# A change to a kernel

A Trainium2 kernel in raw Bass. Each change is traced through the code before it is run; then its result is given, and at the end why.

## The inputs

From the reference program:

~~~python
D_MODEL = 2048
BATCH = 1
SEQ = 512
DEPTH = 1
HEAD_DIM = 128
N_FOX_HEADS = 8
N_NSA_HEADS = 8
N_NSA_KV_HEADS = 2
NSA_GROUP = N_NSA_HEADS // N_NSA_KV_HEADS
FOX_WIDTH = N_FOX_HEADS * HEAD_DIM
NSA_WIDTH = N_NSA_HEADS * HEAD_DIM
NSA_KV_WIDTH = N_NSA_KV_HEADS * HEAD_DIM
MIX_WIDTH = FOX_WIDTH + NSA_WIDTH
N_BRANCH = 3
CMP_BLOCK = 32
CMP_STRIDE = 16
SEL_BLOCK = 64
N_SEL = 8
WINDOW = 512
Q_BLOCK = 128
N_BUCKETS = 32
MAX_DISTANCE = 128
D_FF = -(-(8 * D_MODEL) // (3 * 256)) * 256
N_MOD = 6
IN_SPLITS = (FOX_WIDTH, FOX_WIDTH, FOX_WIDTH, N_FOX_HEADS, NSA_WIDTH,
             N_BRANCH * NSA_KV_WIDTH, N_BRANCH * NSA_KV_WIDTH, N_BRANCH * N_NSA_HEADS)
IN_WIDTH = 3 * FOX_WIDTH + N_FOX_HEADS + NSA_WIDTH + 2 * N_BRANCH * NSA_KV_WIDTH + N_BRANCH * N_NSA_HEADS
SCALE = HEAD_DIM ** -0.5
EPS = 1e-6
NEG = -1e30
FORCE = 1e6
kernel_name = 'hymba_fox_nsa_adaln_block'
_drawn_inputs = setup_inputs
def setup_inputs(seed: int = 0) -> dict:
    key = jax.random.key(seed)
    ks = jax.random.split(key, 20)
    nrm = lambda k, shape, sc: jax.random.normal(k, shape, jnp.float32) * sc
    gain = lambda k, shape: 1.0 + 0.02 * jax.random.normal(k, shape, jnp.float32)
    return {
        'x': nrm(ks[0], (BATCH, SEQ, D_MODEL), 1.0),
        'c': nrm(ks[1], (BATCH, D_MODEL), 1.0),
        'ada_w': nrm(ks[2], (DEPTH, D_MODEL, N_MOD * D_MODEL), 0.02),
        'ada_b': nrm(ks[3], (DEPTH, N_MOD * D_MODEL), 0.02),
        'norm1_gain': gain(ks[4], (DEPTH, D_MODEL)),
        'norm2_gain': gain(ks[5], (DEPTH, D_MODEL)),
        'w_in': nrm(ks[6], (DEPTH, D_MODEL, IN_WIDTH), D_MODEL ** -0.5),
        'fox_f_bias': jax.random.uniform(ks[7], (DEPTH, N_FOX_HEADS), jnp.float32, 1.0, 4.0),
        'fox_q_gain': gain(ks[8], (DEPTH, HEAD_DIM)),
        'fox_k_gain': gain(ks[9], (DEPTH, HEAD_DIM)),
        'nsa_q_gain': gain(ks[10], (DEPTH, HEAD_DIM)),
        'nsa_k_gain': gain(ks[11], (DEPTH, N_BRANCH, HEAD_DIM)),
        'nsa_cmp_pos': nrm(ks[12], (DEPTH, 2, CMP_BLOCK, HEAD_DIM), 0.1),
        'nsa_cmp_w1': nrm(ks[13], (DEPTH, 2, CMP_BLOCK * HEAD_DIM, HEAD_DIM), (CMP_BLOCK * HEAD_DIM) ** -0.5),
        'nsa_cmp_w2': nrm(ks[14], (DEPTH, 2, HEAD_DIM, HEAD_DIM), HEAD_DIM ** -0.5),
        'rel_bias': nrm(ks[15], (N_BUCKETS, N_NSA_HEADS), 0.1),
        'mix_out_gain': gain(ks[16], (DEPTH, MIX_WIDTH)),
        'w_out': nrm(ks[17], (DEPTH, MIX_WIDTH, D_MODEL), MIX_WIDTH ** -0.5),
        'ffn_w_gate': nrm(ks[18], (DEPTH, D_MODEL, D_FF), D_MODEL ** -0.5),
        'ffn_w_up': nrm(jax.random.fold_in(ks[18], 1), (DEPTH, D_MODEL, D_FF), D_MODEL ** -0.5),
        'ffn_w_down': nrm(ks[19], (DEPTH, D_FF, D_MODEL), D_FF ** -0.5),
    }
def setup_inputs(seed=0):
    import zlib
    import numpy as np
    out = dict(_drawn_inputs(seed))
    spreads = {}
    factors = {'norm1_gain': 7.249,
     'norm2_gain': 4.745,
     'fox_q_gain': 8.0,
     'fox_k_gain': 8.0,
     'nsa_q_gain': 8.0,
     'nsa_k_gain': 8.0,
     'rel_bias': 6.188,
     'mix_out_gain': 5.473}
    for name, (base, spread) in spreads.items():
        noise = np.random.default_rng([zlib.crc32(name.encode()), seed]).standard_normal(out[name].shape)
        drawn = base * np.exp(spread * noise) if base else spread * noise
        out[name] = jnp.asarray(drawn.astype(out[name].dtype))
    for name, factor in factors.items():
        out[name] = (out[name] * factor).astype(out[name].dtype)
    return out
~~~

## The kernel

This version passes the check below. Parts that the changes do not touch are left out, as marked.

~~~python
from contextlib import ExitStack
import numpy as np
import concourse.bass as bass
from concourse import mybir
F32 = mybir.dt.float32
F32R = mybir.dt.float32r
BF16 = mybir.dt.bfloat16
ALU = mybir.AluOpType
ACT = mybir.ActivationFunctionType
AX = mybir.AxisListType
P = 128
S = 512
ST = S // P
D = 2048
KT = D // P
NH = 8
DFF = 5632
NBUCKET, MAXDIST = 32, 128
CB, CS = 32, 16
NCMP = (S - CB) // CS + 1
# ... lines 21 to 27 left out
CK = 2
CW = 512
NSTAGE, NW = 4, 2
GCH = KT // CK
G_OUT, G_FF = 11, 15
NFB = DFF // CW
NREV, NFWD = 640, 992
R_C, R_N1, R_N2, R_MIX, R_FQ, R_FK, R_NQ, R_NK = 0, 16, 32, 48, 64, 65, 66, 67
NPAR = 70
# ... lines 37 to 42 left out
def ada_plan():
    plan = {}
    for groups, first in ((range(0, 6), 0), (range(6, 11), ADA_STEPS // 2)):
# ... lines 46 to 50 left out
def hybrid_layer(nc, A, out):
    with ExitStack() as ctx:
        base = (nc.sbuf_base + 63) // 64 * 64
        RH, RQ = base, base + 65536
        RW = RQ + 57344
        RX = RW + 32768
        RM = RX + 32768
        def at(name, shape, dt, offset):
            return nc.alloc_sbuf_tensor_at(name, shape, dt, offset=offset)
        def sem(name):
            return ctx.enter_context(nc.semaphore(name))
        hhi = at("hhi", [P, KT, S], F32R, RH)
        hlo = at("hlo", [P, KT, S], F32R, RH + 32768)
# ... lines 64 to 73 stand in the diff
        wsmall_lo = at("wsmall_lo", [P, KT, NSMALL], F32R, RQ + 51200)
        fl = at("fl", [NSMALL, S], F32, RQ + 53248)
        fl2 = at("fl2", [NSMALL, S], F32, RQ + 55296)
        acc_sq = at("acc_sq", [P, D], F32, RQ)
        fq = at("fq", [P, NH, S], F32, RQ)
        fk = at("fk", [P, NH, S], F32, RQ + 16384)
        fv = at("fv", [P, ST, 2 * CW], F32, RQ + 32768)
        nq = at("nq", [P, NH, S], F32, RQ + 16384)
# ... lines 82 to 87 left out
        ostage = at("ostage", [P, 2, ST, CW], F32, RQ + 32768)
# ... lines 89 to 101 left out
        ssn = at("ssn", [P, S], F32, RX + 2048)
# ... lines 103 to 119 left out
        par = small("par", [P, NPAR])
# ... lines 121 to 129 left out
        ones = small("ones", [P, P])
        identb = small("identb", [P, P], BF16)
        maskb = small("maskb", [P, P], BF16)
        eps = small("eps", [P, 1])
# ... lines 134 to 144 left out
        ssf = small("ssf", [P, S])
# ... lines 146 to 153 left out
        PS = ctx.enter_context(nc.psum_tensor("PS", [P, 8, S], F32))
# ... lines 155 to 168 left out
        gates_e, z_done, fexp, forget_ready, gates_ready, gates_pe, gates_nat = (sem(n) for n in (
# ... lines 170 to 172 left out
        w_hi, w_lo, w_used = sem("w_hi"), sem("w_lo"), sem("w_used")
        tile_done = sem("tile_done")
        bank_free = [sem(f"bank_free{b}") for b in range(8)]
        evac, sq_done, ss_pe, ln_done, r_done, norm_done = (sem(n) for n in (
            "evac", "sq_done", "ss_pe", "ln_done", "r_done", "norm_done"))
        ada_in = [sem(f"ada_in{b}") for b in range(3)]
        ada_acc = sem("ada_acc")
        sel_ready, ready_small = sem("sel_ready"), sem("ready_small")
        s_pe, s_max, s_exp, p_done, t_pe, t_act, t_dve, o_pe, o_sb, o_ssq, ss_acc = (sem(n) for n in (
            "scores_pe", "scores_max", "scores_exp", "probs_done", "transposed_pe", "transposed_act",
            "transposed_dve", "out_pe", "out_sb", "out_squared", "squares_summed"))
        rel_in, w1_in, unf, hid_pe, hid_exp, hid_done, kcv_pe, kc_copied, kc_sq, kc_ss, kc_r, kc_ready, vc_ready = (
            sem(n) for n in ("rel_in", "w1_in", "unfolded", "hid_pe", "hid_exp", "hid_done", "kcv_pe",
                             "kc_copied", "kc_squared", "kc_ss", "kc_r", "kc_ready", "vc_ready"))
        sc_pe, sc_sub, sc_exp, pc_done, pct_pe, pct_sb = (sem(n) for n in (
            "cmp_scores", "cmp_shifted", "cmp_exp", "cmp_probs", "cmp_transposed", "cmp_transposed_sb"))
        pv_done, ry_ln, rh_ln, kc_ln = (sem(n) for n in ("pv_done", "ry_ln", "rh_ln", "kc_ln"))
        flip_pe, flip_sb, cmpb_in = sem("flip_pe"), sem("flip_sb"), sem("cmpb_in")
        mod2_pe, mod2_done = sem("mod2_pe"), sem("mod2_done")
        y_full, y_hi, y_lo = sem("y_full"), sem("y_hi"), sem("y_lo")
        ssy_pe, ry_done = sem("ssy_pe"), sem("ry_done")
# ... lines 194 to 200 stand in the diff
        w_in_t = w_in.rearrange("(k p) n -> p k n", p=P)
        ada_t = A["ada_w"][0].rearrange("(k p) n -> k p n", p=P)
        def group_cols(g):
            if g < 4:
                return [(C_FQ + CW * g, CW)]
            if g < 6:
                return [(C_FV + CW * (g - 4), CW)]
            if g < 8:
                return [(C_NQ + CW * (g - 6), CW)]
# ... lines 210 to 215 left out
        NORMED = (0, 1, 2, 3, 6, 7, 8)
# ... lines 217 to 235 left out
        def uses(g):
            return 1 + g // 2
# ... lines 238 to 241 left out
        UF = NH
# ... lines 243 to 256 left out
        def _(sp):
# ... lines 258 to 283 left out
            def ada(a):
                if a >= 3:
                    sp.wait_ge(ada_acc, a - 2)
                comp, k, half = 2 + a // 32, a % 32 // 2, a % 2
                c0 = D * comp + 1024 * half
                sp.dma_start(ada_ring[:, a % 3, :], ada_t[k, :, c0:c0 + 1024]).then_inc(ada_in[a % 3], 16)
            def free_stage(c):
                if c >= NSTAGE:
                    sp.wait_ge(w_lo, c - NSTAGE + 1)
            def project_in(g):
# ... lines 294 to 299 stand in the diff
                            sp.dma_start(stage[:, c % NSTAGE, :, n0:n0 + n],
                                         w_in_t[:, CK * j:CK * j + CK, c0:c0 + n]).then_inc(landed[c % NSTAGE], 16)
                    else:
# ... lines 303 to 315 stand in the diff
            for h in range(NH):
                at_h = h * (NREV + NFWD)
                sp.dma_start(rel_rev[:, h, :], bass.AP(tensor=line_d.tensor, offset=at_h,
                                                       ap=[[1, P], [1, S]])).then_inc(rel_in, 16)
            sp.wait_ge(w_used, 11 * GCH)
            for h in range(NH):
                at_h = h * (NREV + NFWD) + NREV + S - 1 - (CB - 1) - CS * (NCMP - 1)
                sp.dma_start(cmp_bias[:, h, :], bass.AP(tensor=line_d.tensor, offset=at_h,
                                                        ap=[[CS, NCMP], [1, S]])).then_inc(cmpb_in, 16)
            for b in range(2):
                sp.dma_start(w1[b][:, :, :], A["nsa_cmp_w1"][0, b].rearrange("(j d) n -> d j n", d=P)).then_inc(w1_in, 16)
# ... lines 327 to 342 left out
            def columns(w, i, c):
                for j in range(GCH):
                    sp.wait_ge(w_lo, c + j - NSTAGE + 1)
                    sp.dma_start(stage[:, j % NSTAGE, :, :],
                                 w[:, CK * j:CK * j + CK, bass.ds(CW * i, CW)]).then_inc(stage_in[j % NSTAGE], 16)
            def rows_of_down(i, c):
                for j in range(GCH):
                    sp.wait_ge(w_lo, c + j - NSTAGE + 1)
                    c0 = CW * (j // 2)
                    sp.dma_start(stage[:, j % NSTAGE, :, :],
                                 down_w[:, bass.ds(4 * i + CK * (j % 2), CK), c0:c0 + CW]
                                 ).then_inc(stage_in[j % NSTAGE], 16)
            c = GCH * G_FF
            columns(gate_w, 0, c)
            with sp.Fori(0, NFB - 1) as i:
                at_i = c + GCH + 3 * GCH * i
                columns(up_w, i, at_i)
                columns(gate_w, i + 1, at_i + GCH)
                rows_of_down(i, at_i + 2 * GCH)
            last = c + GCH + 3 * GCH * (NFB - 1)
            columns(up_w, NFB - 1, last)
# ... lines 364 to 373 stand in the diff
            pe.wait_ge(consts, 1)
            pe.wait_ge(par_in, 11 * 16)
            tr(PS[:, 0, 0:NPAR], parn[:, :], ident[0:NPAR, 0:NPAR]).then_inc(par_t, 1)
            tr(PS[:, 1, 0:96], adabn[:, :], ident[0:96, 0:96]).then_inc(par_t, 1)
            tr(PS[:, 2, 0:2 * CB], cposn[:, :], ident[0:2 * CB, 0:2 * CB]).then_inc(par_t, 1)
            pe.wait_ge(x_in, 16 * ST)
# ... lines 380 to 415 left out
            def columns_tile(b, slot, kk, t, k, start, stop, rhi=None, rlo=None):
# ... lines 417 to 427 left out
            def gemm(c, first_bank, free, tile, chunks=GCH, mid=None, before=None):
                for j in range(chunks):
                    pe.wait_ge(w_lo, c + j + 1)
                    for t in range(4):
                        if j == 0:
                            pe.wait_ge(bank_free[first_bank + t], free)
                        for kk in range(CK):
                            k = CK * j + kk
                            if before is not None and t == 0:
                                before(k)
                            last = tile(first_bank + t, j % NW, kk, t, k, k == 0, k == CK * chunks - 1)
                        if j == chunks - 1 and t < 3:
                            last.then_inc(tile_done, 1)
                    last.then_inc(w_used, 1)
                    if mid is not None and j == 3:
                        mid()
# ... lines 444 to 448 left out
            def project_in(g):
                mid = (lambda: squares(g - 1)) if g - 1 in NORMED and g != 6 else None
                gemm(GCH * g, bank(g, 0), uses(g), tokens_tile if g in NATURAL else columns_tile, mid=mid)
# ... lines 452 to 494 left out
            def fox_scores(h):
                def bias(o, t, n):
                    mm(o, sel[:, h, :], cumb[:, 0:n], start=False, stop=False)
                    return mm(o[:, n - P:n], identb[:, :], maskb[:, :], start=False, stop=True)
                scores(h, lambda t: fq[:, h, P * t:P * (t + 1)], lambda n: fk[:, h, 0:n], bias)
            fox_scores(0)
            for h in range(NH):
                transposes(h)
                if h + 1 < NH:
                    fox_scores(h + 1)
# ... lines 505 to 517 stand in the diff
            pe.wait_ge(rel_in, 16 * NH)
            for h in range(NH):
                if h >= 3:
                    pe.wait_ge(flip_sb, h - 2)
                mm(PS[:, 4 + h % 3, :], flip[:, :], rel_rev[:, h, :], start=True, stop=True).then_inc(flip_pe, 1)
            pe.wait_ge(w1_in, 48)
            pe.wait_ge(unf, 2)
            for b in range(2):
                for j in range(CB):
# ... lines 527 to 530 left out
            mm(PS[:, 2, 0:2 * NCMP], w2[:, 0, :], hid[:, 0, :], start=True, stop=True).then_inc(kcv_pe, 1)
# ... lines 532 to 561 left out
            for h in range(NH):
                kv = h // 4
                for win in range(2):
                    u = UF + 2 * h + win
                    transposes(u)
                    if win == 0:
                        nsa_scores(h, 1)
                        cmp_scores(h)
                        if h >= 1:
                            pe.wait_ge(o_sb, UF + h)
                    else:
# ... lines 573 to 575 left out
                        for t in range(ST):
                            last = tr(PS[0:NCMP, 7, P * t:P * (t + 1)], probc[:, t, 0:NCMP], ident[:, :])
                        last.then_inc(pct_pe, 1)
# ... lines 579 to 591 stand in the diff
            pe.wait_ge(rh_done, 1)
            def down_tile(half):
                def tile(b, slot, kk, t, k, start, stop):
                    f = CK * half + kk
# ... lines 596 to 639 stand in the diff
            act.preload_act_table_set("natural_log_exp_and_others")
            act.wait_ge(consts, 1)
            act.wait_ge(x_in, 16 * ST)
            for t in range(ST):
                f(acc_sq[:, :], xnat[:, t, :], ACT.Square, accum_out=ssx[:, t:t + 1]).then_inc(act_s, 1)
                act.wait_ge(act_s, t + 1)
            f(rx[:, :], ssx[:, :], ACT.Ln, bias=eps[:, :], scale=1.0 / D).then_inc(act_s, 1)
            act.wait_ge(act_s, ST + 1)
            f(rx[:, :], rx[:, :], ACT.Exp, scale=-0.5).then_inc(rx_done, 1)
            act.wait_ge(par_done, 3)
            f(t16[:, :], par[:, R_C:R_C + KT], ACT.Exp, scale=-1.0).then_inc(exp_c, 1)
            for k in range(KT):
                act.wait_ge(xt_pe, k + 1)
                f(xt0[:, k, :], PS[:, k % 8, :], ACT.Copy).then_inc(xt_sb, 1)
# ... lines 654 to 666 left out
            def hi(c):
                if c // GCH == 9:
                    act.wait_ge(split_in[c % NSTAGE], 16 * (c % GCH // NSTAGE + 1))
                act.wait_ge(stage_in[c % NSTAGE], 16 * (c // NSTAGE + 1))
                if c >= NW:
                    act.wait_ge(w_used, c - NW + 1)
                f(whi[:, c % NW, :, :], stage[:, c % NSTAGE, :, :], ACT.Copy).then_inc(w_hi, 1)
            def hi_at(c, j):
                act.wait_ge(stage_in[j % NSTAGE], (c + j - j % NSTAGE) * 4 + 16)
                act.wait_ge(w_used, c + j - NW + 1)
                f(whi[:, j % NW, :, :], stage[:, j % NSTAGE, :, :], ACT.Copy).then_inc(w_hi, 1)
# ... lines 678 to 681 left out
            def norm_factors(g):
                for t in range(4):
# ... lines 684 to 686 left out
                        act.wait_ge(norm_done, n - 4)
                    b = bank(g, t)
                    f(rb[:, t, :], PS[:, b, :], ACT.Ln, bias=eps[:, :], scale=1.0 / P).then_inc(bank_free[b], 1)
# ... lines 690 to 699 stand in the diff
                act.wait_ge(h_full, k + 1)
                f(hhi[:, k, :], xt0[:, k, :], ACT.Copy).then_inc(h_hi, 1)
                if k == 3:
                    hi(0)
                    hi(1)
            act.wait_ge(small_pe, 1)
            f(fl2[:, :], PS[0:NSMALL, 6, :], ACT.Exp, scale=-1.0).then_inc(gates_e, 1)
            act.wait_ge(z_done, 1)
            f(fb[:, :], fb[:, :], ACT.Exp, scale=-1.0).then_inc(fexp, 1)
            act.wait_ge(fexp, 1)
            f(fb[:, :], fb[:, :], ACT.Ln, bias=ones[0:NH, 0:1]).then_inc(fexp, 1)
# ... lines 711 to 714 left out
            def exp_tiles(u, fox):
                for i, t in enumerate(TS):
# ... lines 717 to 719 left out
                    src = PS[:, b, c0:c0 + n] if fox else prob[:, p0:p0 + n]
                    f(prob[:, p0:p0 + n], src, ACT.Exp, bias=nmax[:, t:t + 1], scale=1.0 if fox else -1.0,
                      accum_out=psum_row[:, t:t + 1]).then_inc(s_exp, 1)
            def transposed_out(u):
                act.wait_ge(t_pe, 4 * (u + 1))
                if u >= 1:
                    act.wait_ge(pv_done, u)
                f(probT[:, 0:S], PS[:, 3, :], ACT.Copy).then_inc(t_act, 1)
            def head_out(n, dst):
                if n < UF:
                    act.wait_ge(pv_done, n + 1)
                else:
                    act.wait_ge(o_pe, n - UF + 1)
                f(dst, PS[:, 6, :], ACT.Copy)
# ... lines 734 to 742 stand in the diff
            for h in range(NH):
# ... lines 744 to 751 stand in the diff
                act.wait_ge(flip_pe, h + 1)
                f(rel[:, h, :], PS[:, 4 + h % 3, :], ACT.Copy).then_inc(flip_sb, 1)
            for b in range(2):
                act.wait_ge(hid_pe, b + 1)
                f(hid2[:, b, :], PS[:, b, 0:2 * NCMP], ACT.Exp, scale=-1.0).then_inc(hid_exp, 1)
            act.wait_ge(kcv_pe, 3)
            act.wait_ge(kc_copied, 1)
            f(hid2[:, 0, :], PS[:, 2, 0:2 * NCMP], ACT.Square).then_inc(kc_sq, 1)
            act.wait_ge(kc_ss, 1)
# ... lines 761 to 766 stand in the diff
                    u = UF + 2 * h + win
                    transposed_out(u)
                    if win == 0:
                        exp_tiles(u + 1, False)
                        act.wait_ge(sc_sub, h + 1)
                        f(probc[:, :, 0:NCMP], probc[:, :, 0:NCMP], ACT.Exp).then_inc(sc_exp, 1)
                    else:
                        if h + 1 < NH:
# ... lines 775 to 789 stand in the diff
                    act.wait_ge(bank_free[bank(g, t)], uses(g + 2))
# ... lines 791 to 798 stand in the diff
            c = GCH * G_FF
            hi(c)
            hi(c + 1)
            square_x1(G_FF - 1)
            act.wait_ge(ssh_pe, 1)
            f(ssf[:, :], PS[:, 0, :], ACT.Ln, bias=eps[:, :], scale=1.0 / D).then_inc(rh_ln, 1)
            act.wait_ge(rh_ln, 1)
            f(ssf[:, :], ssf[:, :], ACT.Exp, scale=-0.5).then_inc(rh_done, 1)
# ... lines 807 to 812 stand in the diff
                    f(silu_g[:, t, :], PS[:, 4 + t, :], ACT.Silu).then_inc(bank_free[4 + t], 1)
            def high_of_g(i):
# ... lines 815 to 822 stand in the diff
                for j in range(2, 3 * GCH + 2):
                    hi_at(at_i, j)
                    if j == GCH + 2:
                        high_of_g(i)
                    if j == 2 * GCH + 1:
                        silu_tiles(3 * (G_FF + 2) + 18 * i, at_i + 2 * GCH)
            n = NFB - 1
            at_n = c + GCH + 3 * GCH * n
            for j in range(2, 2 * GCH):
                hi(at_n + j)
# ... lines 833 to 843 stand in the diff
            own = [0]
            def then(ins):
                own[0] += 1
# ... lines 847 to 849 left out
            v.tensor_copy(par[:, :], PS[:, 0, 0:NPAR]).then_inc(par_done, 1)
            v.tensor_copy(adab[:, :], PS[:, 1, 0:96]).then_inc(par_done, 1)
            v.tensor_copy(cpos[:, :], PS[:, 2, 0:2 * CB]).then_inc(par_done, 1)
# ... lines 853 to 892 left out
            def lo(c):
                dve.wait_ge(w_hi, c + 1)
                v.tensor_tensor(wlo[:, c % NW, :, :], stage[:, c % NSTAGE, :, :], whi[:, c % NW, :, :].bitcast(F32),
                                ALU.subtract).then_inc(w_lo, 1)
# ... lines 897 to 900 left out
            def ada(a):
                k, half = a % 32 // 2, a % 2
                part = acc[:, a // 32 % 2, 1024 * half:1024 * (half + 1)]
                dve.wait_ge(ada_in[a % 3], 16 * (a // 3 + 1))
                src = ada_ring[:, a % 3, :]
                if k == 0:
                    v.tensor_scalar(part, src, silu_c[:, 0:1], None, ALU.mult).then_inc(ada_acc, 1)
                else:
                    dve.wait_ge(ada_acc, a - 1)
                    v.scalar_tensor_tensor(out=part, in0=src, scalar=silu_c[:, k:k + 1], in1=part,
                                           op0=ALU.mult, op1=ALU.add).then_inc(ada_acc, 1)
            def tiles_out(g):
                for t in range(4):
                    await_tile(dve, g, t)
                    if g in NORMED:
                        v.tensor_scalar(tile_of(g, t), PS[:, bank(g, t), :], gain_of(g, t), None,
                                        ALU.mult).then_inc(evac, 1)
                    else:
                        v.tensor_copy(tile_of(g, t), PS[:, bank(g, t), :]).then_inc(bank_free[bank(g, t)], 1)
            def normalise(g):
# ... lines 921 to 926 stand in the diff
                    for a in plan[g, j]:
                        ada(a)
                    if g not in (0, 6) and j == 1:
                        tiles_out(g - 1)
                    if g - 1 in NORMED and j == 6:
                        normalise(g - 1)
            lo(0)
            for a in plan[0, 0]:
                ada(a)
# ... lines 936 to 940 left out
            dve.sem_inc(bank_free[6], 1)
# ... lines 942 to 968 left out
            def score_tile(u, i, h):
# ... lines 970 to 973 left out
                src = PS[:, b, c0:c0 + n]
                if u < UF:
                    v.tensor_reduce(nmax[:, t:t + 1], src, AX.X, ALU.max, negate=True).then_inc(s_max, 1)
                else:
                    p0 = P_SB[t]
                    v.tensor_tensor_reduce(out=prob[:, p0:p0 + n], in0=src, in1=rel[:, h, P * (3 - t):S],
                                           scale=-1.0, scalar=3e38, op0=ALU.add, op1=ALU.min,
# ... lines 981 to 1004 left out
            def sum_squares(n, dst):
                dve.wait_ge(o_sb, n + 1)
                if n % NH == 0:
                    v.tensor_copy(dst[:, :], o_sq[:, :]).then_inc(ss_acc, 1)
                else:
                    dve.wait_ge(ss_acc, n)
                    v.tensor_tensor(dst[:, :], dst[:, :], o_sq[:, :], ALU.add).then_inc(ss_acc, 1)
# ... lines 1012 to 1014 left out
            v.tensor_copy(gate[:, :, :], PS[:, 7, 0:ST * NSMALL].rearrange("p (t n) -> p t n", t=ST)).then_inc(gates_nat, 1)
            modulation(1, 2)
            dve.sem_inc(mod2_done, 1)
            for h in range(NH):
                transposed_out(h)
                if h + 1 < NH:
# ... lines 1021 to 1028 stand in the diff
                for j in range(CB):
                    for kv in range(2):
                        src = nk[:, 4 + 2 * b + kv, j:j + CS * (NCMP - 1) + 1:CS]
                        last = v.tensor_scalar(unfold[:, b, j, NCMP * kv:NCMP * (kv + 1)], src,
                                               cpos[:, CB * b + j:CB * b + j + 1], None, ALU.add)
                last.then_inc(unf, 1)
            for b in range(2):
# ... lines 1036 to 1038 left out
                v.tensor_tensor(hid[:, b, :], hid2[:, b, :], PS[:, b, 0:2 * NCMP], ALU.mult).then_inc(hid_done, 1)
            dve.wait_ge(kcv_pe, 1)
            kcs = PS[:, 2, 0:2 * NCMP].rearrange("p (h c) -> p h c", h=2)
            v.tensor_scalar(kc[:, :, 0:NCMP], kcs, par[:, R_NK:R_NK + 1], None, ALU.mult).then_inc(kc_copied, 1)
            dve.wait_ge(kc_r, 1)
            v.tensor_tensor(kc[:, :, 0:NCMP], kc[:, :, 0:NCMP], hid2[:, 1, :].rearrange("p (h c) -> p h c", h=2),
                            ALU.mult).then_inc(kc_ready, 1)
# ... lines 1046 to 1055 left out
            def cmp_probs(h):
# ... lines 1057 to 1061 left out
                v.tensor_tensor(probc[:, :, 0:NCMP], s, cmax[:, :].unsqueeze(2).to_broadcast([P, ST, NCMP]),
                                ALU.subtract).then_inc(sc_sub, 1)
            def cmp_weights(h):
# ... lines 1065 to 1067 left out
                then(v.tensor_tensor(csum[:, :], csum[:, :], gate[:, :, NH + 3 * h], ALU.mult))
                then(v.tensor_tensor(csum[:, :], csum[:, :], rowok[:, :], ALU.mult))
                v.tensor_tensor(probc[:, :, 0:NCMP], probc[:, :, 0:NCMP],
                                csum[:, :].unsqueeze(2).to_broadcast([P, ST, NCMP]), ALU.mult).then_inc(pc_done, 1)
            unit_scores(UF, 0, gate_at(0, 1))
            for h in range(NH):
                for win in range(2):
                    u = UF + 2 * h + win
                    transposed_out(u)
# ... lines 1077 to 1103 stand in the diff
                    n = 4 * (g - G_OUT) + t
                    await_tile(dve, g, t)
                    v.scalar_tensor_tensor(out=xT[:, n, :], in0=PS[:, bank(g, t), :], scalar=mod[:, 2, n:n + 1],
                                           in1=xT[:, n, :], op0=ALU.mult, op1=ALU.add).then_inc(bank_free[bank(g, t)], 1)
                for n in range(4 * (g - G_OUT), 4 * (g - G_OUT) + 4):
                    dve.wait_ge(x1_sq, n + 1)
                    if n == 0:
                        v.tensor_copy(ssf[:, :], x1_sqt[:, 0, :]).then_inc(x1_acc, 1)
# ... lines 1112 to 1119 stand in the diff
            c = GCH * G_FF
            lo(c)
            lo(c + 1)
            x1_tiles(G_FF - 1)
            dve.wait_ge(rh_done, 1)
            for k in range(KT + 1):
                if k < KT:
                    if k >= 4:
                        dve.wait_ge(h2_lo, k - 3)
                    v.scalar_tensor_tensor(out=h2t[:, k % 4, :], in0=xT[:, k, :], scalar=mod[:, 4, k:k + 1],
                                           in1=ssf[:, :], op0=ALU.mult, op1=ALU.mult).then_inc(h2_t, 1)
                if k >= 1:
                    dve.wait_ge(h2_hi, k)
# ... lines 1133 to 1156 stand in the diff
                    lo_at(at_i, j)
                    if j == GCH + 1:
                        silu_times_up(i, at_i)
                    if j == GCH + 3:
                        low_of_g(i)
                    if j > 2 * GCH + 2 and j % 2 == 1:
                        down_out((j - 2 * GCH - 3) // 2, 3 * (G_FF + 3) + 18 * i, at_i + 2 * GCH)
            n = NFB - 1
            at_n = c + GCH + 3 * GCH * n
            for j in range(2, GCH):
# ... lines 1167 to 1179 stand in the diff
            done = [0]
            def then(ins):
                done[0] += 1
# ... lines 1183 to 1235 left out
~~~

## The check

Each version is built for the chip and then run in the instruction-level simulator with its race detector on. The run must end, and the outputs must be finite and agree with the reference within bounds. A version can fail by a data race, a semaphore race, a deadlock, NaN or inf, wrong values, a read of memory that it has not written, or a refusal by the build. The simulator fills memory that was never written with NaN and refuses most reads of bytes that still belong to an earlier tile.

## Change 1, to the kernel above

~~~diff
--- before.py
+++ after.py
@@ -64,10 +64,10 @@
         ada_first = [at(f"ada_first{b}", [P, 2 * D], F32, RH + 16384 * b) for b in range(3)]
         onehot = at("onehot", [NBUCKET + 1, NREV + NFWD], F32, RH + 49152)
         line = at("line", [NH, NREV + NFWD], F32, RH + 49152 + 6656)
-        cmp_bias = at("cmp_bias", [NCMP, NH, S], F32, RH)
+        cmp_bias = at("cmp_bias", [NCMP, NH, S], F32, RH + 49152)
         rel = at("rel", [P, NH, S], F32, RH + 16384)
         rel_rev = at("rel_rev", [P, NH, S], F32, RW)
-        w1 = [at(f"w1_{b}", [P, CB, P], F32, RH + 32768 + 16384 * b) for b in range(2)]
+        w1 = [at(f"w1_{b}", [P, CB, P], F32, RH + 32768 * b) for b in range(2)]
         xt0 = at("xt0", [P, KT, S], F32, RQ)
         acc_first = at("acc_first", [P, 2 * D], F32, RQ + 32768)
         wsmall_hi = at("wsmall_hi", [P, KT, NSMALL], F32R, RQ + 49152)
@@ -194,7 +194,7 @@
         xT_in, x1_sq, x1_acc = sem("xT_in"), sem("x1_sq"), sem("x1_acc")
         ssh_pe, rh_done, h2_t, h2_hi, h2_lo = sem("ssh_pe"), sem("rh_done"), sem("h2_t"), sem("h2_hi"), sem("h2_lo")
         g_hi, g_lo, pool_s = sem("g_hi"), sem("g_lo"), sem("pool_self")
-        fin_pe, fin_sb = sem("fin_pe"), sem("fin_sb")
+        fin_pe, fin_sb, fin_last = sem("fin_pe"), sem("fin_sb"), sem("fin_last")
         out_sent = [sem(f"out_sent{b}") for b in range(2)]
         plan = ada_plan()
         w_in, w_o = A["w_in"][0], A["w_out"][0]
@@ -294,6 +294,10 @@
                 for j in range(GCH):
                     c = GCH * g + j
                     free_stage(c)
+                    if g == 6 and j == NSTAGE:
+                        sp.wait_ge(pv_done, UF)
+                        for a in range(plan[g, 0][0], plan[g, NSTAGE][0]):
+                            ada(a)
                     pieces = group_cols(g)
                     if len(pieces) == 2:
                         for (c0, n), n0, landed in zip(pieces, (0, 256), (split_in, stage_in)):
@@ -303,13 +307,10 @@
                         c0, n = pieces[0]
                         sp.dma_start(stage[:, c % NSTAGE, :, :],
                                      w_in_t[:, CK * j:CK * j + CK, c0:c0 + n]).then_inc(stage_in[c % NSTAGE], 16)
-                    for a in plan[g, j]:
-                        ada(a)
-            for g in range(6):
-                project_in(g)
-            for g in range(6, 11):
-                if g == 6:
-                    sp.wait_ge(pv_done, UF)
+                    if g != 6 or j >= NSTAGE:
+                        for a in plan[g, j]:
+                            ada(a)
+            for g in range(11):
                 project_in(g)
             sp.wait_ge(line_out, 16)
             sp.wait_ge(w_lo, 11 * GCH)
@@ -364,10 +365,17 @@
             rows_of_down(NFB - 1, last + GCH)
             out_t = out[0].rearrange("(t p) n -> p t n", p=P)
             for dg in range(4):
-                sp.wait_ge(fin_sb, 4 * (dg + 1))
-                sp.dma_start(out_t[:, :, CW * dg:CW * (dg + 1)], ostage[:, dg % 2, :, :]).then_inc(out_sent[dg % 2], 16)
+                for t in range(ST):
+                    if dg < 3:
+                        sp.wait_ge(fin_sb, 4 * dg + t + 1)
+                    elif t % 2 == 0:
+                        sp.wait_ge(fin_sb, 12 + t // 2 + 1)
+                    else:
+                        sp.wait_ge(fin_last, t // 2 + 1)
+                    sp.dma_start(out_t[:, t, CW * dg:CW * (dg + 1)], ostage[:, dg % 2, t, :]
+                                 ).then_inc(out_sent[dg % 2], 16)
             for b in range(2):
-                sp.wait_ge(out_sent[b], 32)
+                sp.wait_ge(out_sent[b], 2 * 16 * ST)
         @block.tensor
         def _(pe):
             mm, tr = nc.tensor.matmul, nc.tensor.transpose
@@ -505,13 +513,15 @@
                 if h >= 1:
                     pe.wait_ge(o_sb, h)
                 values(h, lambda kb, h=h: fv[:, kb, P * h:P * (h + 1)], True, True).then_inc(pv_done, 1)
-            pe.wait_ge(ss_acc, NH)
-            pe.wait_ge(gates_nat, 1)
-            pe.wait_ge(mod2_done, 1)
-            mm(PS[:, 7, :], ones[:, :], ssf[:, :], start=True, stop=True).then_inc(ssy_pe, 1)
+            def fox_mean():
+                pe.wait_ge(ss_acc, NH)
+                pe.wait_ge(gates_nat, 1)
+                pe.wait_ge(mod2_done, 1)
+                mm(PS[:, 7, :], ones[:, :], ssf[:, :], start=True, stop=True).then_inc(ssy_pe, 1)
+            gemm(GCH * 6, 0, uses(6), columns_tile, mid=fox_mean)
             pe.wait_ge(o_sb, NH)
             pe.wait_ge(ry_done, 1)
-            for g in range(6, 11):
+            for g in range(7, 11):
                 project_in(g)
             for b in range(8):
                 pe.wait_ge(bank_free[b], uses(12 - b // 4))
@@ -579,13 +589,16 @@
                     values(u, lambda kb, c0=2 * P * win + P * kv: nv[:, kb, c0:c0 + P], win == 0, False).then_inc(pv_done, 1)
                 pe.wait_ge(pct_sb, h + 1)
                 mm(PS[:, 6, :], vc[:, kv, :], probcT[:, :], start=False, stop=True).then_inc(o_pe, 1)
-            pe.wait_ge(ss_acc, 2 * NH)
-            mm(PS[:, 7, :], ones[:, :], ssn[:, :], start=True, stop=True).then_inc(ssy_pe, 1)
+            def nsa_mean():
+                pe.wait_ge(ss_acc, 2 * NH)
+                mm(PS[:, 0, :], ones[:, :], ssn[:, :], start=True, stop=True).then_inc(ssy_pe, 1)
             pe.wait_ge(o_sb, 2 * NH)
-            pe.wait_ge(ry_done, 2)
             for g in range(G_OUT, G_FF):
+                if g == G_OUT + 1:
+                    pe.wait_ge(ry_done, 2)
                 gemm(GCH * g, bank(g, 0), uses(g), columns_tile,
-                     before=(lambda k: pe.wait_ge(y_lo, k + 1)) if g == G_OUT else None)
+                     before=(lambda k: pe.wait_ge(y_lo, k + 1)) if g == G_OUT else None,
+                     mid=nsa_mean if g == G_OUT else None)
             pe.wait_ge(x1_acc, KT)
             pe.wait_ge(bank_free[0], uses(16))
             mm(PS[:, 0, :], ones[:, :], ssf[:, :], start=True, stop=True).then_inc(ssh_pe, 1)
@@ -596,44 +609,55 @@
                     return columns_tile(b, slot, kk, t, k, half == 0 and kk == 0, half == 1 and kk == 1,
                                         ghi[:, f, :], glo[:, f, :])
                 return tile
-            def down_blocks(c, used, lots):
-                pe.wait_ge(g_lo, lots)
-                for dg in range(4):
-                    first = 4 * (dg % 2)
-                    for half in range(2):
-                        j = 2 * dg + half
-                        pe.wait_ge(w_lo, c + j + 1)
-                        for t in range(4):
-                            if half == 0:
-                                pe.wait_ge(bank_free[first + t], used[dg % 2] + dg // 2)
-                            for kk in range(CK):
-                                last = down_tile(half)(first + t, j % NW, kk, t, 0, None, None)
-                            if half == 1 and t < 3:
-                                last.then_inc(tile_done, 1)
-                        last.then_inc(w_used, 1)
+            def down_group(c, dg, first, used, lots=None, mid=None):
+                for half in range(2):
+                    j = 2 * dg + half
+                    pe.wait_ge(w_lo, c + j + 1)
+                    for t in range(4):
+                        if half == 0:
+                            pe.wait_ge(bank_free[first + t], used)
+                        for kk in range(CK):
+                            if lots is not None and t == 0:
+                                pe.wait_ge(g_lo, lots + CK * half + kk + 1)
+                            last = down_tile(half)(first + t, j % NW, kk, t, 0, None, None)
+                        if half == 1 and t < 3:
+                            last.then_inc(tile_done, 1)
+                    last.then_inc(w_used, 1)
+                    if half == 0 and mid is not None:
+                        mid()
             c = GCH * G_FF
             gemm(c, 4, uses(15), columns_tile, before=lambda k: pe.wait_ge(h2_lo, k + 1))
             with pe.Fori(0, NFB - 1) as i:
                 at_i = c + GCH + 3 * GCH * i
                 gemm(at_i, 0, uses(16) + 3 * i, columns_tile)
                 gemm(at_i + GCH, 4, uses(15) + 1 + 3 * i, columns_tile)
-                down_blocks(at_i + 2 * GCH, (uses(16) + 1 + 3 * i, uses(15) + 2 + 3 * i), 4 * i + 4)
+                for dg in range(4):
+                    used = (uses(16) + 1 + 3 * i, uses(15) + 2 + 3 * i)[dg % 2] + dg // 2
+                    down_group(at_i + 2 * GCH, dg, 4 * (dg % 2), used, 4 * i if dg == 0 else None)
             n = NFB - 1
             last_c = c + GCH + 3 * GCH * n
             gemm(last_c, 0, uses(16) + 3 * n, columns_tile)
-            down_blocks(last_c + GCH, (uses(16) + 1 + 3 * n, uses(15) + 1 + 3 * n), 4 * n + 4)
-            for dg in range(4):
+            def by_token(dg, first):
                 for t in range(4):
-                    pe.wait_ge(bank_free[t], uses(16) + 3 * n + 3)
-                    if dg >= 1:
-                        pe.wait_ge(bank_free[4 + t], uses(15) + 3 * n + 3)
+                    pe.wait_ge(bank_free[(0, 4, 0, 0)[dg] + t], final[dg])
                 for t in range(ST):
-                    b = 4 * (dg % 2) + t
-                    if dg >= 2:
-                        pe.wait_ge(fin_sb, 4 * (dg - 2) + t + 1)
+                    b = first + t
+                    if dg == 0:
+                        pe.wait_ge(bank_free[b], final[1])
+                    if dg in (1, 2):
+                        pe.wait_ge(fin_sb, 4 * (dg - 1) + t + 1)
                     for d in range(4):
                         last = tr(PS[:, b, P * d:P * (d + 1)], xT[:, 4 * dg + d, P * t:P * (t + 1)], ident[:, :])
                     last.then_inc(fin_pe, 1)
+            used0, used1 = uses(16) + 1 + 3 * n, uses(15) + 1 + 3 * n
+            final = (used0 + 1, used1 + 1, used0 + 2, used0 + 3)
+            down_group(last_c + GCH, 0, 0, used0, 4 * n)
+            down_group(last_c + GCH, 1, 4, used1)
+            down_group(last_c + GCH, 2, 0, used0 + 1)
+            by_token(0, 4)
+            down_group(last_c + GCH, 3, 0, used0 + 2, mid=lambda: by_token(1, 4))
+            by_token(2, 4)
+            by_token(3, 0)
         @block.scalar
         def _(act):
             f = nc.scalar.activation
@@ -690,10 +714,12 @@
                     act.wait_ge(bank_free[b], uses(g + 2))
                     f(rb[:, t, :], rb[:, t, :], ACT.Exp, scale=-0.5).then_inc(r_done, 1)
             def project_in(g):
-                for j in range(GCH):
+                for j in range(2 if g == 6 else 0, GCH):
                     hi(GCH * g + j)
                     if g - 1 in NORMED and j == 1:
                         square_tiles(g - 1)
+                    if g == 6 and j == 5:
+                        mean_factor(1, 7, ssf, NH * P)
                     if g - 1 in NORMED and j == 5:
                         norm_factors(g - 1)
             for k in range(KT):
@@ -734,9 +760,9 @@
                 if n >= 1:
                     act.wait_ge(ss_acc, n)
                 f(o_sq[:, :], PS[:, 6, :], ACT.Square).then_inc(o_sb, 1)
-            def mean_factor(n, dst, width):
+            def mean_factor(n, b, dst, width):
                 act.wait_ge(ssy_pe, n)
-                f(dst[:, :], PS[:, 7, :], ACT.Ln, bias=eps[:, :], scale=1.0 / width).then_inc(ry_ln, 1)
+                f(dst[:, :], PS[:, b, :], ACT.Ln, bias=eps[:, :], scale=1.0 / width).then_inc(ry_ln, 1)
                 act.wait_ge(ry_ln, n)
                 f(dst[:, :], dst[:, :], ACT.Exp, scale=-0.5).then_inc(ry_done, 1)
             exp_tiles(0, True)
@@ -744,8 +770,10 @@
                 transposed_out(h)
                 if h + 1 < NH:
                     exp_tiles(h + 1, True)
+                if h == NH - 2:
+                    hi(GCH * 6)
+                    hi(GCH * 6 + 1)
                 head_out(h, fq[:, h, :])
-            mean_factor(1, ssf, NH * P)
             for g in range(6, 11):
                 project_in(g)
             for h in range(NH):
@@ -761,6 +789,9 @@
             f(hid2[:, 1, :], PS[:, 2, 64:64 + 2 * NCMP], ACT.Ln, bias=eps[:, :], scale=1.0 / P).then_inc(kc_ln, 1)
             act.wait_ge(kc_ln, 1)
             f(hid2[:, 1, :], hid2[:, 1, :], ACT.Exp, scale=-0.5).then_inc(kc_r, 1)
+            def mixed_hi(k):
+                act.wait_ge(y_full, k + 1)
+                f(hhi[:, k, :], (fq if k < NH else nq)[:, k % NH, :], ACT.Copy).then_inc(y_hi, 1)
             exp_tiles(UF, False)
             for h in range(NH):
                 for win in range(2):
@@ -775,15 +806,18 @@
                             exp_tiles(u + 1, False)
                         act.wait_ge(pct_pe, h + 1)
                         f(probcT[:, :], PS[0:NCMP, 7, :], ACT.Copy).then_inc(pct_sb, 1)
-                head_out(UF + h, nq[:, h, :])
-            mean_factor(2, ssn, NH * P)
-            for k in range(KT):
-                act.wait_ge(y_full, k + 1)
-                src = fq[:, k, :] if k < NH else nq[:, k - NH, :]
-                f(hhi[:, k, :], src, ACT.Copy).then_inc(y_hi, 1)
-                if k == 1:
+                mixed_hi(h)
+                if h == NH - 2:
                     hi(GCH * G_OUT)
                     hi(GCH * G_OUT + 1)
+                head_out(UF + h, nq[:, h, :])
+            hi(GCH * G_OUT + 2)
+            hi(GCH * G_OUT + 3)
+            mean_factor(2, 0, ssn, NH * P)
+            for k in range(NH, KT):
+                mixed_hi(k)
+                if k % 2 == 1:
+                    hi(GCH * G_OUT + k // 2)
             def square_x1(g):
                 for t in range(4):
                     n = 4 * (g - G_OUT) + t
@@ -791,8 +825,8 @@
                     if n >= 2:
                         act.wait_ge(x1_acc, n - 1)
                     f(x1_sqt[:, n % 2, :], xT[:, n, :], ACT.Square).then_inc(x1_sq, 1)
-            for g in range(G_OUT, G_FF):
-                for j in range(2 if g == G_OUT else 0, GCH):
+            for g in range(G_OUT + 1, G_FF):
+                for j in range(GCH):
                     hi(GCH * g + j)
                     if g > G_OUT and j == 1:
                         square_x1(g - 1)
@@ -807,6 +841,8 @@
             for k in range(KT):
                 act.wait_ge(h2_t, k + 1)
                 f(hhi[:, k, :], h2t[:, k % 4, :], ACT.Identity, bias=mod[:, 3, k:k + 1]).then_inc(h2_hi, 1)
+                if k >= 3 and k % 2 == 1:
+                    hi(c + (k + 1) // 2)
             def silu_tiles(tiles, chunks):
                 for t in range(4):
                     await_ff(act, t, tiles, chunks)
@@ -815,8 +851,7 @@
                 for t in range(4):
                     act.wait_ge(bank_free[t], uses(16) + 3 * i + 1)
                     f(ghi[:, t, :], gfull[:, t, :], ACT.Copy).then_inc(g_hi, 1)
-            for j in range(2, GCH + 2):
-                hi(c + j)
+            hi(c + GCH + 1)
             silu_tiles(3 * G_FF, c + GCH)
             with act.Fori(0, NFB - 1) as i:
                 at_i = c + GCH + 3 * GCH * i
@@ -833,11 +868,12 @@
                 if j == GCH + 1:
                     high_of_g(n)
             for dg in range(4):
-                for t in range(ST):
+                if dg >= 2:
+                    act.wait_ge(out_sent[dg % 2], 16 * ST)
+                for t in range(ST) if dg < 3 else (0, 2):
                     act.wait_ge(fin_pe, 4 * dg + t + 1)
-                    if dg >= 2:
-                        act.wait_ge(out_sent[dg % 2], 16)
-                    f(ostage[:, dg % 2, t, :], PS[:, 4 * (dg % 2) + t, :], ACT.Copy).then_inc(fin_sb, 1)
+                    b = (4 if dg < 3 else 0) + t
+                    f(ostage[:, dg % 2, t, :], PS[:, b, :], ACT.Copy).then_inc(fin_sb, 1)
         @block.vector
         def _(dve):
             v = nc.vector
@@ -921,6 +957,16 @@
                 for t in range(4):
                     dve.wait_ge(r_done, normed_before(g) + t + 1)
                     v.tensor_tensor(tile_of(g, t), tile_of(g, t), rb[:, t, :], ALU.mult).then_inc(norm_done, 1)
+            def mixed(k, low):
+                y = (fq if k < NH else nq)[:, k % NH, :]
+                if not low:
+                    dve.wait_ge(ry_done, 1 if k < NH else 2)
+                    v.scalar_tensor_tensor(out=y, in0=y, scalar=par[:, R_MIX + k:R_MIX + k + 1],
+                                           in1=(ssf if k < NH else ssn)[:, :], op0=ALU.mult,
+                                           op1=ALU.mult).then_inc(y_full, 1)
+                else:
+                    dve.wait_ge(y_hi, k + 1)
+                    v.tensor_tensor(hlo[:, k, :], y, hhi[:, k, :].bitcast(F32), ALU.subtract).then_inc(y_lo, 1)
             def project_in(g, first=0):
                 for j in range(first, GCH):
                     lo(GCH * g + j)
@@ -1021,8 +1067,14 @@
                     unit_scores(h + 1, h + 1, lambda t: None)
                 if h >= 1:
                     sum_squares(h - 1, ssf)
+                if h == NH - 2:
+                    lo(GCH * 6)
+                    lo(GCH * 6 + 1)
             sum_squares(NH - 1, ssf)
-            for g in range(6, 11):
+            for a in (*plan[6, 0], *plan[6, 1]):
+                ada(a)
+            project_in(6, 2)
+            for g in range(7, 11):
                 project_in(g)
             tiles_out(10)
             for b in range(2):
@@ -1077,27 +1129,27 @@
                     if win == 0:
                         unit_scores(u + 1, h, gate_at(h, 2))
                         cmp_probs(h)
+                        mixed(h, False)
                         if h >= 1:
                             sum_squares(UF + h - 1, ssn)
                     else:
                         cmp_weights(h)
                         if h + 1 < NH:
                             unit_scores(u + 1, h + 1, gate_at(h + 1, 1))
-            sum_squares(2 * NH - 1, ssn)
-            for k in range(KT + 1):
-                if k < KT:
-                    dve.wait_ge(ry_done, 1 if k < NH else 2)
-                    y = fq[:, k, :] if k < NH else nq[:, k - NH, :]
-                    v.scalar_tensor_tensor(out=y, in0=y, scalar=par[:, R_MIX + k:R_MIX + k + 1],
-                                           in1=(ssf if k < NH else ssn)[:, :], op0=ALU.mult,
-                                           op1=ALU.mult).then_inc(y_full, 1)
-                if k >= 1:
-                    y = fq[:, k - 1, :] if k - 1 < NH else nq[:, k - 1 - NH, :]
-                    dve.wait_ge(y_hi, k)
-                    v.tensor_tensor(hlo[:, k - 1, :], y, hhi[:, k - 1, :].bitcast(F32), ALU.subtract).then_inc(y_lo, 1)
-                if k == 3:
+                if h == NH - 2:
                     lo(GCH * G_OUT)
                     lo(GCH * G_OUT + 1)
+                mixed(h, True)
+            sum_squares(2 * NH - 1, ssn)
+            lo(GCH * G_OUT + 2)
+            lo(GCH * G_OUT + 3)
+            for k in range(NH, KT + 1):
+                if k < KT:
+                    mixed(k, False)
+                if k > NH:
+                    mixed(k - 1, True)
+                    if k % 2 == 0:
+                        lo(GCH * G_OUT + k // 2 - 1)
             def x1_tiles(g):
                 dve.wait_ge(xT_in, 16)
                 for t in range(4):
@@ -1112,8 +1164,8 @@
                     else:
                         dve.wait_ge(x1_acc, n)
                         v.tensor_tensor(ssf[:, :], ssf[:, :], x1_sqt[:, n % 2, :], ALU.add).then_inc(x1_acc, 1)
-            for g in range(G_OUT, G_FF):
-                for j in range(2 if g == G_OUT else 0, GCH):
+            for g in range(G_OUT + 1, G_FF):
+                for j in range(GCH):
                     lo(GCH * g + j)
                     if g > G_OUT and j == 1:
                         x1_tiles(g - 1)
@@ -1133,24 +1185,25 @@
                     v.scalar_tensor_tensor(out=hlo[:, k - 1, :], in0=h2t[:, (k - 1) % 4, :], scalar=mod[:, 3, k - 1:k],
                                            in1=hhi[:, k - 1, :].bitcast(F32), op0=ALU.add,
                                            op1=ALU.subtract).then_inc(h2_lo, 1)
-            def silu_times_up(i, c):
-                for t in range(4):
+                    if k >= 4 and k % 2 == 0:
+                        lo(c + k // 2)
+            def silu_times_up(i, c, tiles=range(4)):
+                for t in tiles:
                     await_ff(dve, t, 3 * (G_FF + 1) + 18 * i, c + GCH)
                     v.tensor_tensor(gfull[:, t, :], PS[:, t, :], silu_g[:, t, :], ALU.mult).then_inc(bank_free[t], 1)
-            def low_of_g(i):
-                for t in range(4):
+            def low_of_g(i, tiles=range(4)):
+                for t in tiles:
                     dve.wait_ge(g_hi, 4 * i + t + 1)
                     v.tensor_tensor(glo[:, t, :], gfull[:, t, :], ghi[:, t, :].bitcast(F32),
                                     ALU.subtract).then_inc(g_lo, 1)
-            def down_out(dg, tiles, chunks):
+            def down_out(dg, tiles, chunks, first=None):
                 for t in range(4):
                     n = 4 * dg + t
                     await_ff(dve, t, tiles + 3 * dg, chunks + 2 * dg + 2)
-                    b = 4 * (dg % 2) + t
+                    b = (4 * (dg % 2) if first is None else first) + t
                     v.scalar_tensor_tensor(out=xT[:, n, :], in0=PS[:, b, :], scalar=mod[:, 5, n:n + 1],
                                            in1=xT[:, n, :], op0=ALU.mult, op1=ALU.add).then_inc(bank_free[b], 1)
-            for j in range(2, GCH + 2):
-                lo(c + j)
+            lo(c + GCH + 1)
             with dve.Fori(0, NFB - 1) as i:
                 at_i = c + GCH + 3 * GCH * i
                 for j in range(2, 3 * GCH + 2):
@@ -1167,13 +1220,21 @@
                 lo(at_n + j)
             lo(at_n + GCH)
             lo(at_n + GCH + 1)
-            silu_times_up(n, at_n)
-            low_of_g(n)
+            for t in range(5):
+                if t < 4:
+                    silu_times_up(n, at_n, (t,))
+                if t >= 1:
+                    low_of_g(n, (t - 1,))
             for j in range(2, GCH + 2):
                 if j < GCH:
                     lo(at_n + GCH + j)
                 if j % 2 == 1:
-                    down_out((j - 3) // 2, 3 * (G_FF + 2) + 18 * n, at_n + GCH)
+                    dg = (j - 3) // 2
+                    down_out(dg, 3 * (G_FF + 2) + 18 * n, at_n + GCH, (0, 4, 0, 0)[dg])
+            dve.wait_ge(out_sent[1], 16 * ST)
+            for t in (1, 3):
+                dve.wait_ge(fin_pe, 12 + t + 1)
+                v.tensor_copy(ostage[:, 1, t, :], PS[:, t, :]).then_inc(fin_last, 1)
         @block.gpsimd
         def _(pool):
             g = nc.gpsimd
~~~

### Trace

1. Hunks in order.
   - Allocation: `cmp_bias` moves to RH+49152, `w1[0]` to RH, `w1[1]` to RH+32768.
   - New semaphore `fin_last`.
   - SP: group 6 is prefetched before `pv_done`; output goes out per token tile.
   - PE: group 6 starts earlier with `fox_mean` as `mid`; `nsa_mean` moves to bank 0; `down_group` and `by_token` replace the tail.
   - ACT and DVE: weight splits 48, 49, 88 and 89 move into the attention loops; the Fox half of `mixed` moves into the NSA loop; h2 splits are interleaved; DVE takes two of the last copies.

2. Layout. `hhi` is RH..32768 and `hlo` is 32768..65536. A [P,8,512] F32 block is 16384 B, and so is `w1[b]`. So `hhi[0..7]` lies on `w1[0]`, `hhi[8..15]` on `rel`, `hlo[0..7]` on `w1[1]`, `hlo[8..15]` on `cmp_bias`. Does the DMA into the new places meet live data? `cmp_bias` and `w1` are issued after `sp.wait_ge(w_used, 11 * GCH)`, when PE has finished with `hhi`/`hlo`, and after `sp.wait_ge(line_out, 16)`, so `line` has been sent. Those two waits order the loads.

3. Early `mixed` writes. `mixed_hi(0)` overwrites `w1[0]`; ACT earlier passed `act.wait_ge(hid_pe, b + 1)` for both b. DVE's `hlo[:,0]` write comes after its `kcv_pe` wait, and PE issues that product after the hidden matmuls. `rel` is overwritten from `mixed_hi(8)`, which needs `y_full` 9, and DVE produces that after its last `score_tile`. `hlo[:,8]` comes after all `cmp_probs` and `cmp_weights` on DVE. The new addresses are matched to this order.

4. SP group 6. Chunks 48..51: `free_stage(51)` needs `w_lo` 48. At j=4, `free_stage(52)` needs `w_lo` 49, then `pv_done` 8, then the ada steps of chunks 0..3, then DMA 52. DVE runs `lo(48)`, `lo(49)` at h=6, then after `sum_squares(7)` plan 0 and 1, `lo(50)`, plan 2, `lo(51)`, plan 3, `lo(52)`. Chunks 50 and 51 are already loaded, so the ring drains before `lo(52)`. ACT `hi(50)` needs `w_used` 49, which PE j=0 gives with `w_lo` 49. No cycle. `ada_plan` is partly left out; ranges running on from chunk to chunk are what the code indexes.

5. PE group 6 on banks 0..3 no longer waits for `o_sb` first. Could attention still be reading them? Every score is read before the probabilities that the transposes need, and bank 3's copies precede `values`, by the left-out waits in those helpers. Bank 6, read by `head_out(7)`, is outside 0..3, and `pe.wait_ge(o_sb, NH)` still precedes group 7. `fox_mean` uses bank 7, so its start flag cannot clear bits of the open group: the Trainium skill's PSUM page limits the clear to the bank written. ACT calls `mean_factor(1, 7, ...)` after `hi(53)`, which needs `w_used` 52, given by PE before `mid`. `ry_done` 1 precedes group 7's bank 7.

6. NSA loop. DVE `mixed(h, False)` raises `y_full`; ACT `mixed_hi(h)` runs after the exponentials of the next unit and after `pct_sb`; DVE `mixed(h, True)` waits `y_hi` h+1 after having done `unit_scores` and `cmp_weights`. ACT needs nothing from DVE beyond that point. At h=6 `hi(88)` needs `w_used` 87, already reached. The SP lines that load stage 88 (327 to 342) are left out, so their gate is not visible.

7. Group 11 on banks 4..7. PE j=0..3 needs `y_lo` 1..8, given in the loop, and `w_lo` 92 from `lo(90)`, `lo(91)`. ACT `hi(91)` needs `w_used` 90, given by j=1. `nsa_mean` then writes bank 0; ACT reads it; group 12 waits `ry_done` 2. Next, ACT k=9 does `hi(92)`, 11→93, 13→94, 15→95; DVE k=10 does `lo(92)`, 12→93, 14→94, 16→95. `hi(94)` needs `w_used` 93, i.e. j=4, needing `lo(92)` and `y_lo` 10, both by DVE k=10. All eight chunks are split once, so the later loops starting at `G_OUT + 1` are right.

8. h2. ACT k=3→c+2, ..., k=15→c+8, then c+9; DVE k=4→c+2, ..., k=16→c+8, then c+9. `hi(c+8)` needs `w_used` c+7, i.e. j=6, which needs `lo(c+6)` (DVE k=12) and `h2_lo` 14 (DVE k=14). DVE k=14 then waits `w_hi` c+8 from ACT k=13, whose `hi(c+7)` needs j=5. Progress holds.

9. Bank counts at the tail, n=10, `uses(16)`=9, `uses(15)`=8. After `silu_times_up`, banks 0..3 stand at 40=`used0`; dg0→41, dg2→42, dg3→43. Banks 4..7 stand at 39=`used1`; dg1→40. `final` = (41, 40, 42, 43) agrees, and `down_out` uses `(0, 4, 0, 0)[dg]`. In the loop, `g_lo` waits 4i+1..4i+4 cover f=0..3 before each first use at t=0; the other t come later on PE.

10. Tail progress. DVE: lo 2, 3, `down_out(0)`, lo 4, 5, `down_out(1)`, lo 6, 7, `down_out(2)`, `down_out(3)`. PE by_token(0) needs 41 and 40, both before lo 6; lo 7 needs `w_used` of j=5, which precedes by_token(0). dg3 needs 42 from `down_out(2)`. The transposes between its halves go to banks 4..7 after `fin_sb` t+1, so the open sums in 0..3 keep their bits. ACT has finished all `hi` before its copies. by_token(3, 0) waits for 43 on all four banks.

11. Outputs. `fin_sb` reaches 12 after dg0..2, then 13 and 14 for t=0, 2; SP waits 13 and 14. `fin_last` 1 and 2 serve t=1, 3. ACT and DVE read different banks. Can `out_sent` 64 be met by mixed DMAs? The dg+2 transfers of a slot are issued only after ACT passed 64 and raised `fin_sb`, so 64 means the first four landed. DVE's t=1, 3 writes also wait for 64. The total of 128 matches.

12. Does writing `ostage` (RQ+32768) while dg3 runs hit `ghi`/`glo`? Their offsets are left out, as are those of `stage`, `whi` and some of the attention buffers. No printed line shows an overlap with `ghi`/`glo`.

13. Last DVE interleave: `low_of_g(n, (t-1,))` needs `g_hi` 4n+t; ACT's `high_of_g(n)` follows `hi(at_n+9)` and waits `bank_free[t]` 40, raised one step earlier. This closes.

14. Weighing: no printed line gives a fault. The riskiest access is the early `hhi[0..7]`/`hlo[0..7]` write over `w1`, closed for `hhi` by `act.wait_ge(hid_pe, b + 1)`. What remains open is hidden: the stage gate for chunk 88 (a hang) and the aliasing of `ostage` (a race). The forecast is a pass.

Verdict before the run: it passes the check (chance of passing: 75 in 100).

### Result

The version passed the check.

## Why change 1 passed

A near version failed with a data race:

~~~text
RaceCondition: Single-core race (core 0)
WRITE(ostage_78) without proper synchronization with prior op READ(ostage_78) that updates out_sent1 to 32, but this WRITE only waited on out_sent1 >= 0. The prior op is SDMA packets on HWDGE queue of SP (qSPDynamicHW) engines 0,1,2,3,4,5,6,7,8,9,10,11,12,13,14,15 (#582 on engine 0).
Prior Instruction I-981 :  SP DMACopy wait:S[fin_sb]>=6 out=[dt.float32@out_0_set+262656:[[2048, 128], [1, 512]]] in=[dt.float32@ostage_78_set+2560:[[4096, 128], [1, 512]]] queue=qSPDynamicHW mode=Copy oob_is_err=True cce_op=AluOpType.bypass single_packet=False ant_dge_precooked=True  update:S[out_sent1]+=16
[cut]
~~~

From that version to this one:

~~~diff
--- before.py
+++ after.py
@@ -1232,4 +1232,5 @@
                     dg = (j - 3) // 2
                     down_out(dg, 3 * (G_FF + 2) + 18 * n, at_n + GCH, (0, 4, 0, 0)[dg])
+            dve.wait_ge(out_sent[1], 16 * ST)
             for t in (1, 3):
                 dve.wait_ge(fin_pe, 12 + t + 1)
~~~

The weakest place is the last pair of output copies that moved to VectorE. `v.tensor_copy(ostage[:, 1, t, :], PS[:, t, :])` for t = 1 and 3 overwrites slot 1, which the dg = 1 DMAs read. The line that keeps this right is `dve.wait_ge(out_sent[1], 16 * ST)`, a wait for 64 and so for all four dg = 1 transfers.

The near version differs by that line alone. Its message names I-981, which waits for `fin_sb` >= 6 = 4·1 + 1 + 1, so dg = 1, t = 1; its source offset 2560 = 2048 + 512 is slot 1, t = 1. The write that "only waited on out_sent1 >= 0" is then the VectorE copy for t = 1.

Nothing else orders it. `fin_pe` reports transposes. PE's own `fin_sb` waits end at 8, which shows that ScalarE has filled slot 1, not that the DMAs have read it. ScalarE's wait on `out_sent` covers only its own t = 0 and 2.

The deciding rule comes from the code and the message, and the Trainium skill's DMA page agrees: the full semaphore count is what shows a DMA complete. All of slot 1's dg = 3 DMAs are issued after the count has reached 64, so they cannot help to meet this wait.

On a chip. No chip run of this version is shown, and a pass in the simulator leaves that open.

The trace in hindsight. The forecast was right. Step 11 decided it: "DVE's t=1, 3 writes also wait for 64", with the check that later transfers cannot fill that count. Step 11 does not say why `fin_pe` alone would be too weak, and step 14 ranks the `hhi`/`hlo` writes as riskiest instead. Steps 4, 5, 6 and 12 rest partly on left-out lines: `ada_plan`, the attention helpers, the gate for chunk 88, and the offsets beside `ostage`. The pass settles, for the simulator, that chunk 88 does not hang and that no race on `ostage` was found.

To carry over. When part of a copy loop into a buffer that DMAs drain moves to another engine, check that this engine waits for the DMA count that frees the buffer, itself or through a chain of waits; the producer's semaphore and the first engine's wait alone do not cover it.
